# A change to a kernel

A Trainium2 kernel in Tile for eight cores. Each change is traced through the code before it is run; then its result is given, and at the end why.

## The inputs

From the reference program:

~~~python
D_MODEL = 2048
BATCH = 1
SEQ = 256
DEPTH = 1
PLE_DIM = 256
EPS = 1e-6
SSM_WIDTH = D_MODEL // 2
SSM_GROUP = 16
SSM_GROUPS = SSM_WIDTH // SSM_GROUP
SSM_STATE = 64
DT_MIN = 1e-3
DT_MAX = 1e-1
N_HEADS = 8
N_KV_HEADS = 2
HEAD_DIM = 128
ATTN_WIDTH = N_HEADS * HEAD_DIM
Q_LORA_RANK = 512
IDX_HEADS = 16
IDX_DIM = 64
TOPK_MAX = 256
Q_BLOCK = 128
IN_SIZES = (SSM_WIDTH, SSM_WIDTH, Q_LORA_RANK, N_KV_HEADS * HEAD_DIM, N_KV_HEADS * HEAD_DIM,
            ATTN_WIDTH, IDX_DIM, IDX_HEADS, D_MODEL, D_MODEL)
IN_WIDTH = sum(IN_SIZES)
kernel_name = "hybrid_s5_dsa_gated_block"
~~~

The reference program's inputs, by name, type and shape, before any split over the cores:

~~~text
x: bfloat16 [1, 256, 2048]
p: bfloat16 [1, 1, 256, 256]
g_mix: bfloat16 [1, 2048]
w_in: bfloat16 [1, 2048, 8272]
g_q: bfloat16 [1, 512]
w_uq: bfloat16 [1, 512, 1024]
w_uq_idx: bfloat16 [1, 512, 1024]
g_kidx: bfloat16 [1, 64]
a_re: bfloat16 [1, 64, 64]
a_im: bfloat16 [1, 64, 64]
log_dt: bfloat16 [1, 64]
b_re: bfloat16 [1, 64, 64, 16]
b_im: bfloat16 [1, 64, 64, 16]
c_re: bfloat16 [1, 64, 16, 64]
c_im: bfloat16 [1, 64, 16, 64]
d_skip: bfloat16 [1, 1024]
w_glu: bfloat16 [1, 1024, 2048]
w_ssm_out: bfloat16 [1, 1024, 2048]
w_attn_out: bfloat16 [1, 1024, 2048]
w_o: bfloat16 [1, 2048, 2048]
g_ple: bfloat16 [1, 2048]
w_ple_gate: bfloat16 [1, 2048, 2048]
w_ple: bfloat16 [1, 256, 2048]
g_ple_post: bfloat16 [1, 2048]
g_final: bfloat16 [2048]
~~~

## The kernel

This version passes the check below. Parts that the changes do not touch are left out, as marked.

~~~python
from concourse import mybir
import concourse.bass as bass
BF = mybir.dt.bfloat16
F32 = mybir.dt.float32
I32 = mybir.dt.int32
AF = mybir.ActivationFunctionType
OP = mybir.AluOpType
AX = mybir.AxisListType
ET = mybir.EngineType
EPS = 1e-6
MAGIC = 12582912.0
BIG = 1.0e30
MARK = -3.0e38
TWO_PI = 6.283185
G8 = [list(range(8))]
MESH = ("core_a", "core_b", "hbm")
def input_shard_spec():
    return {
        "x": (None, None, MESH),
        "a_re": (None, MESH, None),
        "a_im": (None, MESH, None),
        "log_dt": (None, MESH),
# ... lines 23 to 35 left out
    }
def kernel(tc, ins, outs):
    with tc.manual_schedule(engines={ET.PE, ET.Activation, ET.DVE, ET.Pool, ET.SP}):
        body(tc, ins, outs)
def body(tc, ins, outs):
    nc = tc.nc
    out = outs[0]
    V, S, P, T, Q = nc.vector, nc.scalar, nc.gpsimd, nc.tensor, nc.sync
    pid = nc.partition_id()
    group = {}
    def open_group(outs_, n):
        cm_ = tc.collective(replica_groups=G8, shared_outs=outs_, sems=n)
        cc = cm_.__enter__()
        group.update(cm=cm_, cc=cc, sems=list(cc.sems))
    def close_group():
        group["cm"].__exit__(None, None, None)
    def exchange(dst, src, **kw):
        cc, r = group["cc"], group["sems"].pop(0)
        inc = cc.remote_dma_broadcast_einops(dst, src, remote_sem=r, **kw)
        cc.wait_inc(r, inc, acquire=[dst])
    def allgather(dst, src):
        exchange(dst, src, repeat="R p f -> S p R f")
    def gate(dma, after):
        tc.add_manual_dep(dma.ins, after.ins.name,
                          mybir.DependencyInfo(mybir.DependencyClass.Sync, mybir.DependencyReason.DATA),
                          reason="dma order")
        return dma
    with tc.sbuf_pool(name="sb", bufs=1) as sb, tc.psum_pool(name="ps", bufs=6) as psp, \
            tc.psum_pool(name="pl", bufs=1) as psl:
        def ps(shape, dt=F32, name="ps"):
            return psp.tile(shape, dt, name=name, tag="ps")
        def sbt(shape, dt, name, tag=None):
            return sb.tile(shape, dt, name=name, tag=tag or name)
        winv = ins["w_in"][0].rearrange("(k p) n -> p k n", p=128)
        xs = sbt([128, 2, 256], BF, "xs")
        Q.dma_start(out=xs[:], in_=ins["x"][0].rearrange("(a p) f -> p a f", p=128))
# ... lines 72 to 74 left out
        S.dma_start(out=ldt[:], in_=ins["log_dt"][0].rearrange("(t g) -> t g", g=2))
        S.dma_start(out=prg[:], in_=ins["g_mix"][0].rearrange("(k p) -> k p", p=128))
        S.dma_start(out=pra[0:4, :], in_=ins["a_re"][0].rearrange("(t g) n -> t (g n)", g=2))
        S.dma_start(out=pra[4:8, :], in_=ins["a_im"][0].rearrange("(t g) n -> t (g n)", g=2))
        prq = sbt([4, 128], BF, "prq")
        S.dma_start(out=prq[:], in_=ins["g_q"][0].rearrange("(k p) -> k p", p=128))
# ... lines 81 to 86 left out
        Q.dma_start(out=crn[:, 0], in_=ins["c_re"][0].rearrange("g c n -> (g c) n"))
        Q.dma_start(out=crn[:, 1], in_=ins["c_im"][0].rearrange("g c n -> (g c) n"))
        brn = sbt([128, 2, 4, 16], BF, "brn")
        Q.dma_start(out=brn[:, 0], in_=ins["b_re"][0].rearrange("(t g) n c -> (g n) t c", g=2))
        Q.dma_start(out=brn[:, 1], in_=ins["b_im"][0].rearrange("(t g) n c -> (g n) t c", g=2))
        wk = sbt([128, 16, 80], BF, "wk")
        Q.dma_start(out=wk[:], in_=winv[:, :, 4096:4176])
        prb = sbt([8, 128], BF, "prb")
        V.memset(prb[:], 0.0)
        Q.dma_start(out=prb[4:5, 0:64], in_=ins["g_kidx"][0:1, :])
        Q.dma_start(out=prb[5:6, :], in_=ins["d_skip"][0:1, :])
        Q.dma_start(out=prb[6:8, :], in_=ins["g_ple"][0].rearrange("(k p) -> k p", p=128))
        wuqi = sbt([128, 4, 128], BF, "wuqi")
        Q.dma_start(out=wuqi[:], in_=ins["w_uq_idx"][0].rearrange("(k p) n -> p k n", p=128)[:, :, bass.ds(pid * 128, 128)])
        wuq = sbt([128, 4, 128], BF, "wuq")
        Q.dma_start(out=wuq[:], in_=ins["w_uq"][0].rearrange("(k p) n -> p k n", p=128)[:, :, bass.ds(pid * 128, 128)])
        xts = [sbt([128, 8, 256], BF, "xt0", "B"), sbt([128, 8, 256], BF, "xt1")]
        ssg = sbt([128, 8, 2], F32, "ssg")
        e1 = sbt([128, 8, 256], BF, "e1")
        e1l = sbt([128, 8, 256], BF, "e1l")
        kf = sbt([128, 8, 32], F32, "kf")
        e1q = sbt([128, 5, 8, 32], BF, "e1q")
        e2 = sbt([128, 8, 256], BF, "e2")
        ez = sbt([128, 8, 32], BF, "ez")
# ... lines 111 to 114 left out
        expo = sbt([128, 2], F32, "expo")
        V.memset(expo[:], -0.5)
        warm = sbt([128, 2], F32, "warm")
        S.activation(warm[:], expo[:], AF.Exp)
        onesf = sbt([128, 128], F32, "onesf")
# ... lines 120 to 122 left out
        P.affine_select(out=idf[:], in_=onesf[:], pattern=[[-1, 128]], compare_op=OP.is_equal,
                        fill=0.0, base=0, channel_multiplier=1)
        V.memset(onesb[:], 1.0)
        idb = sbt([128, 128], BF, "idb")
# ... lines 127 to 131 left out
        bd = sbt([128, 2, 4, 4, 2, 16], BF, "bd")
        kd = sbt([128, 3, 128], BF, "kd")
        sel4 = sbt([128, 32], F32, "sel4")
# ... lines 135 to 141 left out
        P.affine_select(out=m01[:], in_=m01[:], pattern=[[1, 480]], compare_op=OP.is_gt,
                        fill=0.0, base=-224, channel_multiplier=-1)
# ... lines 144 to 150 left out
        V.tensor_reduce(par[:].unsqueeze(2), onec[:].rearrange("p (t g) -> p g t", g=2), AX.X, OP.add)
        def junk(n):
            j_ps = ps([128, 512])
            for _ in range(n):
                T.matmul(j_ps[:], lhsT=onesb[:, 0:128], rhs=onesb[:], start=True, stop=True)
        def rsqrt_mean(dst, ssq, n, tmp):
            V.tensor_scalar(tmp, ssq, 1.0 / n, EPS, OP.mult, OP.add)
            P.tensor_tensor(dst, tmp, expo[:, 0:tmp.shape[1]], OP.pow)
# ... lines 159 to 172 left out
        gmix = sbt([128, 16], F32, "gmix")
# ... lines 174 to 182 left out
        are, aim = gmc[:, 0:4], gmc[:, 4:8]
# ... lines 184 to 190 left out
        ag = sbt([128, 276], F32, "ag")
        xh = sbt([128, 16, 256], BF, "xh")
        wqs = sbt([128, 2, 2, 8, 128], BF, "wqs", "wga")
        sn = sbt([128, 2, 276], F32, "sn")
        gall = sbt([128, 8], F32, "gall")
        grole = sbt([128, 1], F32, "grole")
        kfs = sbt([128, 32], F32, "kfs")
        V.memset(gall[:], 1.0)
        V.memset(kfs[:], 0.0)
        V.tensor_copy(gall[:, 0:4], gmc[:, 12:16])
        V.tensor_copy(grole[:], gall[:, bass.ds(pid, 1)])
        for j in range(4):
            if j == 0:
                S.activation(dt_[:], gmc[:, 8:12], AF.Exp)
                P.tensor_mul(th, dt_[:], aim)
                P.tensor_mul(lam, dt_[:], are)
                P.tensor_scalar(kk4, th, 0.15915494309189535, MAGIC, OP.mult, OP.add)
                P.tensor_mul(lamj[:], jv[:], lam.unsqueeze(1).to_broadcast([128, 5, 4]))
                P.tensor_scalar(kk4, kk4, MAGIC, None, OP.subtract)
# ... lines 210 to 236 left out
        q_ps = psl.tile([128, 256], F32, name="q_ps", tag="l")
# ... lines 238 to 245 left out
        rst = sbt([128, 2], F32, "rst")
        def own(kk):
            V.tensor_mul(xof[:, kk], xts[kk][:, :, bass.ds(pid * 32, 32)], gm2[:, kk].unsqueeze(2).to_broadcast([128, 8, 32]))
        V.tensor_scalar(tr[:], tu[:], MAGIC, MAGIC, OP.add, OP.subtract)
# ... lines 250 to 254 left out
        for g in range(2):
            P.tensor_scalar(cd[:, :, g, :], crn[:], par[:, g:g + 1], None, OP.mult)
        S.activation(sn[:, 1, :], ag[:], AF.Sin, scale=0.5 * TWO_PI)
        S.activation(sn[:, 0, :], ag[:], AF.Sin, scale=-TWO_PI)
        P.tensor_mul(dr, are, den)
        P.tensor_mul(di, aim, den)
        S.copy(xo[:, 0], xof[:])
        e1s = sbt([128, 2, 256], BF, "e1s")
        V.tensor_scalar(e1s[:, 0, :], q_ps[:], grole[:], None, OP.mult)
        allgather(e1[:], e1s[:, 0, :])
        g_e1 = V.scalar_tensor_tensor(e1s[:, 1, :], q_ps[:], grole[:], e1s[:, 0, :], OP.mult, OP.subtract)
        allgather(e1l[:], e1s[:, 1, :])
        V.tensor_reduce(ssx[:].unsqueeze(2), ssg[:].rearrange("p r a -> p a r"), AX.X, OP.add)
        rsqrt_mean(rst[:], ssx[:], 2048.0, rtmp[:])
        magt = sbt([128, 4, 64], F32, "magt")
        P.tensor_copy(magt[:], mg5[:, 4, :].unsqueeze(2).to_broadcast([128, 4, 64]))
        P.memset(magt[:, :, 0:1], 0.0)
        V.tensor_sub(xo[:, 1], xof[:], xo[:, 0])
        dg = sbt([128, 2, 128], F32, "dg")
# ... lines 274 to 285 left out
        pc = sbt([128, 8], F32, "pc")
# ... lines 287 to 293 left out
        for a in range(2):
            T.matmul(rb_ps[:, a * 128:(a + 1) * 128], lhsT=onesf[:], rhs=dg[:, a, :], start=True, stop=True)
        kr = sbt([32, 80], F32, "kr")
        ksc = sbt([32, 4], F32, "ksc")
        S.activation(jk[0:32, 0:64], k_ps[:, 0:64], AF.Square, accum_out=ksc[:, 0:1])
        S.copy(kr[:], k_ps[:])
        rbc = sbt([128, 256], F32, "rbc")
        S.copy(rbc[:], rb_ps[:])
        junk(3)
        cn = sbt([128, 276], F32, "cn")
        pw = sbt([128, 2, 5, 4], F32, "pw")
        V.scalar_tensor_tensor(cn[:], sn[:, 1, :], -2.0, sn[:, 1, :], OP.mult, OP.mult)
        V.tensor_mul(pw[:, 1], mg5[:], sn[:, 0, 0:20].rearrange("p (j t) -> p j t", j=5))
        V.tensor_copy(pc[:], pb_ps[:])
        V.scalar_tensor_tensor(pw[:, 0], cn[:, 0:20].rearrange("p (j t) -> p j t", j=5), 1.0, mg5[:], OP.add, OP.mult)
        V.tensor_scalar(nr, pw[:, 0, 1, :], 1.0, None, OP.subtract)
        fre = sbt([128, 2, 4], F32, "fre")
        ai_ = pw[:, 1, 1, :]
        V.tensor_mul(ta, ai_, dr)
        V.tensor_copy(ksc[:, 1:2], ro_ps[:])
# ... lines 314 to 322 left out
        cv = sbt([128, 2, 4, 4, 32], BF, "cv")
        def pwb(i, w):
            return pw[:, i, 0:4, :].unsqueeze(3).to_broadcast([128, 4, 4, w])
        def ctb(i):
            return cT[:, i].unsqueeze(1).to_broadcast([128, 4, 4, 32])
        P.tensor_tensor(ksc[:, 3:4], ksc[:, 2:3], expo[0:32, 0:1], OP.pow)
        P.tensor_mul(cm[:, 0], pwb(0, 32), ctb(0))
        f0 = fre[:, 0].unsqueeze(2).to_broadcast([128, 4, 16])
        f1 = fre[:, 1].unsqueeze(2).to_broadcast([128, 4, 16])
        bb = sbt([128, 2, 4, 16], F32, "bb")
        bt = sbt([128, 2, 4, 16], F32, "bt")
        V.tensor_mul(bt[:, 0], brn[:, 1], f1)
        V.tensor_mul(bt[:, 1], brn[:, 0], f1)
        V.tensor_mul(bb[:, 0], brn[:, 0], f0)
        V.tensor_mul(bb[:, 1], brn[:, 1], f0)
        kdg = sbt([32, 32], F32, "kdg")
        V.tensor_scalar(kdg[:], idf[0:32, 0:32], ksc[:, 3:4], ksc[:, 1:2], OP.mult, OP.mult)
        kn_ps = ps([80, 32])
        T.matmul(kn_ps[:], lhsT=kr[:], rhs=kdg[:], start=True, stop=True)
        junk(2)
        V.tensor_sub(bb[:, 0], bb[:, 0], bt[:, 0])
        V.tensor_add(bb[:, 1], bb[:, 1], bt[:, 1])
        V.tensor_scalar(kfs[0:64, :], kn_ps[0:64, :], pc[0:64, 4:5], None, OP.mult)
        wi = sbt([16, 32], F32, "wi")
        V.tensor_copy(wi[:], kn_ps[64:80, :])
        allgather(kf[:], kfs[:])
        wu = sbt([128, 16, 128], BF, "wu")
        gate(Q.dma_start(out=wu[:], in_=winv[:, :, bass.ds(pid * 128, 128)]), g_e1)
        bm = sbt([128, 4, 4, 4, 16], F32, "bm")
        def bbb(i):
            return bb[:, i].unsqueeze(1).to_broadcast([128, 4, 4, 16])
        P.tensor_mul(cm[:, 1], pwb(1, 32), ctb(2))
        V.tensor_mul(bm[:, 2], pwb(0, 16), bbb(1))
        V.tensor_mul(bm[:, 3], pwb(1, 16), bbb(0))
        V.tensor_mul(bm[:, 0], pwb(0, 16), bbb(0))
        V.tensor_mul(bm[:, 1], pwb(1, 16), bbb(1))
        P.tensor_add(cv[:, 0], cm[:, 0], cm[:, 1])
        for k in range(4):
            S.activation(xh[:, k, :], xts[k % 2][:, k // 2, :], AF.Copy, scale=gmix[:, k:k + 1])
        e1qs = sbt([128, 5, 256], BF, "e1qs")
        S.activation(e1qs[:, 4, :], q_ps[:], AF.Square)
        qqs = []
        for w in (wuqi, wuq):
            qq = ps([128, 256])
            for k in range(4):
                T.matmul(qq[:], lhsT=w[:, k, :], rhs=e1[:, k, :], start=(k == 0), stop=False)
            qqs.append(qq)
        for w, qq in zip((wuqi, wuq), qqs):
            for k in range(4):
                T.matmul(qq[:], lhsT=w[:, k, :], rhs=e1l[:, k, :], start=False, stop=(k == 3))
        for n in range(2):
            S.copy(e1qs[:, 2 * n, :], qqs[n][:])
            g_q = V.tensor_sub(e1qs[:, 2 * n + 1, :], qqs[n][:], e1qs[:, 2 * n, :])
        exchange(e1q[:], e1qs[:], rearrange="R p x (S r) -> S p x R r")
        for g in range(2):
            lo, hi = 64 * g, 64 * g + 64
            P.tensor_add(bd[lo:hi, 1, :, :, g, :], bm[lo:hi, 2], bm[lo:hi, 3])
            V.tensor_sub(bd[lo:hi, 0, :, :, g, :], bm[lo:hi, 0], bm[lo:hi, 1])
        kf2 = kf[:].rearrange("p r t -> p (r t)")
        kx = sbt([128, 2, 256], BF, "kx")
        S.copy(kx[0:64, 0, :], kf2[0:64, :])
        V.tensor_sub(kx[0:64, 1, :], kf2[0:64, :], kx[0:64, 0, :])
        S.copy(kx[64:128, 0, :], kx[0:64, 0, :])
        V.tensor_copy(kx[64:128, 1, :], kx[0:64, 1, :])
        for k in range(4, 16):
            if k < 10:
                S.activation(xh[:, k, :], xts[k % 2][:, k // 2, :], AF.Copy, scale=gmix[:, k:k + 1])
            else:
                V.tensor_scalar(xh[:, k, :], xts[k % 2][:, k // 2, :], gmix[:, k:k + 1], None, OP.mult)
        tab = sbt([128, 2, 4, 64], BF, "tab")
        V.tensor_scalar(tab[:, 0], cn[:, 20:276].rearrange("p (t k) -> p t k", t=4), 1.0, None, OP.add)
        V.tensor_copy(tab[:, 1], sn[:, 0, 20:276].rearrange("p (t k) -> p t k", t=4))
        wsel_ps = ps([128, 4])
        for j in range(4):
            rhs = idf[0:16, 0:16].rearrange("p (b j a) -> p j a b", b=2, j=4)[:, j]
            T.matmul(wsel_ps[32 * j:32 * j + 32, :].rearrange("p (a b) -> p a b", a=2), lhsT=wi[:], rhs=rhs, start=True, stop=True)
        wsel = sbt([128, 4], F32, "wsel")
        V.tensor_copy(wsel[:], wsel_ps[:])
        wred = sbt([128, 4, 32], F32, "wred")
        for m in range(4):
            V.tensor_scalar(wred[:, m, :], sel4[:], wsel[:, m:m + 1], None, OP.mult)
        dd = sbt([128, 128], BF, "dd")
        V.tensor_scalar(dd[:], idb[:], pc[:, 5:6], None, OP.mult)
        bT = sbt([128, 2, 4, 128], BF, "bT")
        for i in range(2):
            bT_ps = ps([128, 4, 128], BF)
            for j in range(4):
                T.transpose(bT_ps[:, j, :], bd[:, i, j].rearrange("p t g c -> p (t g c)"), idb[:])
            S.copy(bT[:, i], bT_ps[:])
        u_ps = ps([128, 256])
        for k in range(16):
            T.matmul(u_ps[:], lhsT=wu[:, k, :], rhs=xh[:, k, :], start=(k == 0), stop=(k == 15))
        P.tensor_mul(cm[:, 2], pwb(1, 32), ctb(1))
        P.tensor_mul(cm[:, 3], pwb(0, 32), ctb(2))
        P.tensor_add(cv[:, 1], cm[:, 2], cm[:, 3])
        kc = sbt([128, 2, 256], F32, "kc")
        kh = sbt([128, 2, 2, 256], BF, "kh")
        P.tensor_add(kc[:], e1[:, 4:6, :], e1l[:, 4:6, :])
        P.tensor_mul(kc[:], kc[:], rbc[:].unsqueeze(1).to_broadcast([128, 2, 256]))
        wza = sbt([128, 16, 128], BF, "wza")
        wzs = sbt([128, 16, 128], BF, "wzs", "wu")
        gate(Q.dma_start(out=wza[:], in_=winv[:, :, bass.ds(pid * 128 + 3072, 128)]), g_q)
        Q.dma_start(out=wzs[:], in_=winv[:, :, bass.ds(pid * 128 + 1024, 128)])
        pr = sbt([128, 2, 256], BF, "pr")
        Q.dma_start(out=pr[:], in_=ins["p"][0, 0].rearrange("(a p) f -> p a f", p=128))
        wple = sbt([128, 2, 256], BF, "wple")
        Q.dma_start(out=wple[:], in_=ins["w_ple"][0].rearrange("(k p) n -> p k n", p=128))
        grow = sbt([1, 2, 256], BF, "grow")
        Q.dma_start(out=grow[:, 0, :], in_=ins["g_ple_post"][0:1, :])
        Q.dma_start(out=grow[:, 1, :], in_=ins["g_final"].rearrange("(o f) -> o f", o=1))
        wglu = sbt([128, 8, 2, 128], BF, "wglu")
        gluv = ins["w_glu"][0].rearrange("(k p) n -> p k n", p=128)
        for i in range(2):
            Q.dma_start(out=wglu[:, :, i, :], in_=gluv[:, :, bass.ds(pid * 128 + 1024 * i, 128)])
        wgs = sbt([128, 16, 256], BF, "wgs")
        Q.dma_start(out=wgs[:], in_=winv[:, :, bass.ds(pid * 256 + 4176, 256)])
        wga = sbt([128, 16, 256], BF, "wga")
        wso = sbt([128, 8, 256], BF, "wso", "bm")
        wao = sbt([128, 8, 256], BF, "wao")
        wo = sbt([128, 16, 256], BF, "wo", "D")
        Q.dma_start(out=wso[:], in_=ins["w_ssm_out"][0].rearrange("(k p) n -> p k n", p=128))
        Q.dma_start(out=wga[:], in_=winv[:, :, bass.ds(pid * 256 + 6224, 256)])
        ub = sbt([128, 256], BF, "ub")
        V.tensor_mul(ub[:], u_ps[:], rbc[:])
        bu = sbt([128, 2, 4, 64], BF, "bu")
        u4 = ub[:].rearrange("p (k i) -> p i k", i=4)
        for t in range(4):
            b_ps = ps([128, 2, 64])
            for i in range(2):
                for j in range(4):
                    T.matmul(b_ps[:, i, :], lhsT=bT[32 * t:32 * t + 32, i, 3 - j, :], rhs=u4[32 * t:32 * t + 32, j, :],
                             start=(j == 0), stop=(j == 3), tile_position=(32 * t, 0))
            S.copy(bu[:, :, t, :], b_ps[:])
        kt_ps = ps([128, 3, 32])
        for tau in range(3):
            for t in range(4):
                for i in range(2):
                    T.matmul(kt_ps[32 * t:32 * t + 32, tau, :], lhsT=bd[:, i, tau, t].rearrange("p g c -> p (g c)"),
                             rhs=cv[:, i, 0, t, :], start=(i == 0), stop=(i == 1), tile_position=(0, 32 * t))
        for t in range(4):
            S.copy(kd[32 * t:32 * t + 32, :, 32 * t:32 * t + 32], kt_ps[32 * t:32 * t + 32])
        rel = sbt([128, 4, 256], F32, "rel")
        for a in range(2):
            r_ps = ps([128, 2, 256])
            lo, hi = 64 * a, 64 * a + 64
            for b in range(2):
                for n, (qa, ka) in enumerate([(0, 0), (1, 0), (0, 1)]):
                    T.matmul(r_ps[:, b, :], lhsT=e1q[lo:hi, qa, 4 * b:4 * b + 4, :].rearrange("p h r -> p (h r)"),
                             rhs=kx[lo:hi, ka, :], start=(n == 0), stop=(n == 2), tile_position=(lo, 0))
            S.activation(rel[:, 2 * a:2 * a + 2, :], r_ps[:], AF.Relu)
        sc_ps = ps([32, 256])
        for m in range(4):
            T.matmul(sc_ps[:], lhsT=wred[:, m, :], rhs=rel[:, m, :], start=(m == 0), stop=(m == 3))
        S.activation(warm[:], expo[:], AF.Tanh)
        V.tensor_add(kd[:, 0, :], kd[:, 0, :], dd[:])
        rt = sbt([128, 4, 4, 64], BF, "rt")
        vr = sbt([128, 2, 4, 64], BF, "vr")
        sc = sbt([128, 2, 4, 64], BF, "sc")
        hh = sbt([128, 2, 4, 64], BF, "hh")
        V.tensor_mul(rt[:, 0], tab[:, 0], bu[:, 0])
        V.tensor_mul(rt[:, 1], tab[:, 1], bu[:, 1])
        V.tensor_mul(rt[:, 2], tab[:, 0], bu[:, 1])
        V.tensor_add(vr[:, 0], rt[:, 0], rt[:, 1])
        V.tensor_mul(rt[:, 3], tab[:, 1], bu[:, 0])
        V.tensor_sub(vr[:, 1], rt[:, 2], rt[:, 3])
        for i in range(2):
            V.tensor_tensor_scan(sc[:, i].rearrange("p t f -> p (t f)"), magt[:].rearrange("p t f -> p (t f)"),
                                 vr[:, i].rearrange("p t f -> p (t f)"), 0.0, OP.mult, OP.add)
        V.tensor_mul(rt[:, 2], tab[:, 1], sc[:, 0])
        P.tensor_mul(rt[:, 0], tab[:, 0], sc[:, 0])
        V.tensor_mul(rt[:, 3], tab[:, 0], sc[:, 1])
        P.tensor_mul(rt[:, 1], tab[:, 1], sc[:, 1])
        P.tensor_sub(hh[:, 0], rt[:, 0], rt[:, 1])
        V.tensor_add(hh[:, 1], rt[:, 2], rt[:, 3])
        S.copy(kh[:, 0], kc[:])
        P.tensor_sub(kh[:, 1], kc[:], kh[:, 0])
        csum = sbt([128, 32], F32, "csum")
        csr = sbt([128, 2, 4, 32], F32, "csr")
        cs_ps = psl.tile([128, 2], F32, name="cs_ps", tag="l")
        qrs = sbt([128, 4], F32, "qrs")
        lsc = sbt([128, 1], F32, "lsc")
        V.tensor_reduce(csum[:].unsqueeze(2), e1q[:, 4, 0:4, :].rearrange("p k r -> p r k"), AX.X, OP.add)
        V.tensor_copy(csr[:, 0], csum[:].unsqueeze(1).to_broadcast([128, 4, 32]))
        V.tensor_copy(csr[:, 1], rbc[:, bass.ds(pid * 32, 32)].unsqueeze(1).to_broadcast([128, 4, 32]))
        for i in range(2):
            T.matmul(cs_ps[:, i:i + 1], lhsT=csr[:, i].rearrange("p j r -> p (j r)"), rhs=onesf[:, 0:1], start=True, stop=True)
        wrk = sbt([32, 256], F32, "wrk")
        V.scalar_tensor_tensor(wrk[:], nc01[:], -BIG, sc_ps[:], OP.mult, OP.add)
        def proj(w, c0, kr=range(16), pp_=None):
            pp_ = pp_ or ps([128, 256])
            for k in kr:
                T.matmul(pp_[:], lhsT=w[:, k, c0:c0 + 128], rhs=xh[:, k, :], start=(k == 0), stop=(k == 15))
            return pp_
        za = sbt([128, 256], F32, "za")
        zat = sbt([128, 256], F32, "zat")
        zs = sbt([128, 256], F32, "zs")
        zst = sbt([128, 256], F32, "zst")
        zab = sbt([128, 256], BF, "zab")
        yh = sbt([128, 256], F32, "yh")
        y2 = sbt([128, 256], F32, "y2")
        yb = sbt([128, 256], BF, "yb")
        gbc = sbt([128, 2, 256], F32, "gbc")
        ppT = sbt([128, 2, 256], BF, "ppT")
        ef = sbt([128, 2, 256], F32, "ef")
        esq = sbt([128, 2], F32, "esq")
        zp = {}
        tb = sbt([128, 256], F32, "tb")
        ysb = sbt([128, 256], BF, "ysb")
        vt = sbt([128, 2, 2, 128], BF, "vt")
        y_ps = psl.tile([128, 256], F32, name="y_ps", tag="y")
        def y_out():
            yv4 = y_ps[:].rearrange("p (k i) -> p i k", i=4)
            for r in range(4):
                m = (r + 1) % 4
                if r == 3:
                    T.matmul(yv4[:, r, :], lhsT=dd[:], rhs=u4[:, r, :], start=True, stop=False, skip_group_check=True)
                else:
                    for tau in range(r + 1):
                        T.matmul(yv4[:, r, :], lhsT=kd[:, tau, :], rhs=u4[:, r - tau, :], start=(tau == 0), stop=False, skip_group_check=True)
                for t in range(4):
                    for i in range(2):
                        o_ = yv4[32 * t:32 * t + 32, r, 1:64] if r < 3 else yv4[32 * t:32 * t + 32, r, :]
                        rh = hh[:, i, t, 0:63] if r < 3 else hh[:, i, t, :]
                        T.matmul(o_, lhsT=cv[:, i, m, t, :], rhs=rh, start=False, stop=(i == 1),
                                 tile_position=(0, 32 * t), skip_group_check=True)
        def v_out():
            for g in range(2):
                v_ps = ps([128, 2, 128], BF)
                for kb in range(2):
                    T.transpose(v_ps[:, kb, :], e1[:, 6 + g, kb * 128:(kb + 1) * 128], idb[:])
                for kb in range(2):
                    S.activation(vt[:, g, kb, :], v_ps[:, kb, :], AF.Copy, scale=rst[:, kb:kb + 1])
        def ple():
            gp_ps = ps([128, 512])
            T.matmul(gp_ps[:], lhsT=onesb[0:1, 0:128], rhs=grow[:].rearrange("o a f -> o (a f)"), start=True, stop=True)
            S.copy(gbc[:].rearrange("p a f -> p (a f)"), gp_ps[:])
            pT_ps = ps([128, 2, 256], BF)
            for k in range(2):
                for a in range(2):
                    T.transpose(pT_ps[:, k, a * 128:(a + 1) * 128], pr[:, a, k * 128:(k + 1) * 128], idb[:])
            S.copy(ppT[:], pT_ps[:])
        def ple_e():
            for a in range(2):
                e_ps = ps([128, 256])
                for k in range(2):
                    T.matmul(e_ps[:], lhsT=ppT[:, k, a * 128:(a + 1) * 128], rhs=wple[:, k, :], start=(k == 0), stop=(k == 1))
                S.activation(jk[:], e_ps[:], AF.Square, accum_out=esq[:, a:a + 1])
                S.copy(ef[:, a, :], e_ps[:])
                P.tensor_mul(ef[:, a, :], ef[:, a, :], gbc[:, 0, :])
        def top0():
            V.tensor_scalar(qrs[:, 0:1], cs_ps[:, 1:2], 1.0 / 128.0, None, OP.mult)
            V.tensor_mul(qrs[:, 1:2], qrs[:, 0:1], qrs[:, 0:1])
            V.scalar_tensor_tensor(qrs[:, 1:2], cs_ps[:, 0:1], 1.0 / 512.0, qrs[:, 1:2], OP.mult, OP.mult)
            V.tensor_scalar(qrs[:, 1:2], qrs[:, 1:2], EPS, None, OP.add)
            P.tensor_tensor(qrs[:, 2:3], qrs[:, 1:2], expo[:, 0:1], OP.pow)
            ple()
            zp["za"] = proj(wza, 0)
            S.copy(za[:], zp["za"][:])
            y_out()
            S.activation(y2[:], y_ps[:], AF.Square)
            S.activation(yh[:], y_ps[:], AF.Copy, scale=0.5)
            S.activation(y2[:], y2[:], AF.Copy, bias=1.0, scale=0.044715)
            P.tensor_mul(za[:], za[:], rbc[:])
            P.tensor_mul(y2[:], y2[:], yh[:])
            S.activation(zat[:], za[:], AF.Tanh, scale=0.5)
            S.activation(y2[:], y2[:], AF.Tanh, scale=2.0 * 0.7978845608028654)
        def top1():
            v_out()
            ple_e()
        def top2():
            zp["zs"] = proj(wzs, 0)
            S.copy(zs[:], zp["zs"][:])
        def top3():
            V.scalar_tensor_tensor(lsc[:], qrs[:, 2:3], 128.0 ** -0.5, qrs[:, 0:1], OP.mult, OP.mult)
            zp["g0"] = proj(wgs, 0)
        def top4():
            V.scalar_tensor_tensor(zab[:], zat[:], 1.0, za[:], OP.add, OP.mult)
            exchange(ez[:], zab[:], rearrange="R p (S r) -> S p R r")
        def top5():
            g_y = V.scalar_tensor_tensor(yb[:], y2[:], 1.0, yh[:], OP.add, OP.mult)
            allgather(e2[:], yb[:])
            gate(Q.dma_start(out=wao[:], in_=ins["w_attn_out"][0].rearrange("(k p) n -> p k n", p=128)), g_y)
            Q.dma_start(out=wo[:], in_=ins["w_o"][0].rearrange("(k p) n -> p k n", p=128))
            P.tensor_mul(zs[:], zs[:], rbc[:])
            S.activation(zst[:], zs[:], AF.Tanh, scale=0.5)
            allgather(eag[:], esq[:])
        def top6():
            pass
        def top7():
            V.scalar_tensor_tensor(zs[:], zst[:], 1.0, zs[:], OP.add, OP.mult)
        fill = [top0, top1, top2, top3, top4, top5, top6, top7]
        m8 = sbt([32, 8, 8], F32, "m8")
        for i in range(8):
# ... lines 616 to 655 left out
        for g in range(2):
# ... lines 657 to 662 left out
            for kb in range(2):
                T.matmul(o_ps[:], lhsT=vt[:, g, kb, :], rhs=pT[:, g, kb, :], start=(kb == 0), stop=(kb == 1))
            o_pss.append(o_ps)
        proj(wgs, 128, range(3, 16), g1_ps)
        z0_ps = proj(wga, 0)
        for g in range(2):
            g_o = V.tensor_mul(of[:, 4 * g:4 * g + 4, :].rearrange("p h r -> p (h r)"), o_pss[g][:],
                               ez[:, 4 * g:4 * g + 4, :].rearrange("p h r -> p (h r)"))
        allgather(e3b[:].rearrange("p c h r -> p c (h r)"), of[:].rearrange("p h r -> p (h r)"))
        z1_ps = proj(wga, 128)
        for i, g_ps in enumerate((zp["g0"], g1_ps)):
            V.tensor_mul(gz[:, i, :], g_ps[:], rbc[:])
            S.activation(gs[:, i, :], gz[:, i, :], AF.Tanh, scale=0.5)
        for i, z_ps in enumerate((z0_ps, z1_ps)):
            V.tensor_mul(gz[:, 2 + i, :], z_ps[:], rbc[:])
            S.activation(ga[:, i, :], gz[:, 2 + i, :], AF.Tanh, scale=0.5)
        close_group()
        os_ = sbt([128, 2, 2, 128], F32, "os_")
# ... lines 681 to 715 left out
        gate(Q.dma_start(out=wpg[:], in_=ins["w_ple_gate"][0].rearrange("(k p) n -> p k n", p=128)), g_m[1])
# ... lines 717 to 759 left out
~~~

## The check

Each version is built for the chip and then run in the instruction-level simulator with its race detector on. The run must end, and the outputs must be finite and agree with the reference within bounds. A version can fail by a data race, a semaphore race, a deadlock, NaN or inf, wrong values, a read of memory that it has not written, or a refusal by the build. The simulator fills memory that was never written with NaN and refuses most reads of bytes that still belong to an earlier tile. Tile gives a tile its slot at its first write; tiles of one tag take their slots in the order in which the code first writes them, while other ready work may be reordered; a deadlock over slots is found when the kernel is built. The race detector takes semaphore waits and drains, with what follows from them, as order. Queue order serves between TensorE's matmuls and transposes, except in the row-tile case below; on another engine it does not order a compute instruction's write after an earlier compute instruction's read, whatever the distance. It also counts as data races, when nothing orders them, two engines on one PSUM bank and 32-partition quadrant, reads included; two matmuls from different row tiles of one tiling mode into one bank and quadrant; and two Pool instructions in which different Q7 cores both read or both write the same 16 partitions, the cores being counted from each operand's start partition. A wait on an engine's compute instruction covers its earlier compute instructions. Most reads of SBUF or PSUM bytes last written under another tensor's name are refused, padding included.

## Change 1, to the kernel above

~~~diff
--- before.py
+++ after.py
@@ -196,7 +196,6 @@
         grole = sbt([128, 1], F32, "grole")
         kfs = sbt([128, 32], F32, "kfs")
         V.memset(gall[:], 1.0)
-        V.memset(kfs[:], 0.0)
         V.tensor_copy(gall[:, 0:4], gmc[:, 12:16])
         V.tensor_copy(grole[:], gall[:, bass.ds(pid, 1)])
         for j in range(4):
@@ -259,11 +258,13 @@
         P.tensor_mul(dr, are, den)
         P.tensor_mul(di, aim, den)
         S.copy(xo[:, 0], xof[:])
+        e1qs = sbt([128, 5, 256], BF, "e1qs")
         e1s = sbt([128, 2, 256], BF, "e1s")
         V.tensor_scalar(e1s[:, 0, :], q_ps[:], grole[:], None, OP.mult)
         allgather(e1[:], e1s[:, 0, :])
         g_e1 = V.scalar_tensor_tensor(e1s[:, 1, :], q_ps[:], grole[:], e1s[:, 0, :], OP.mult, OP.subtract)
         allgather(e1l[:], e1s[:, 1, :])
+        S.activation(e1qs[:, 4, :], q_ps[:], AF.Square)
         V.tensor_reduce(ssx[:].unsqueeze(2), ssg[:].rearrange("p r a -> p a r"), AX.X, OP.add)
         rsqrt_mean(rst[:], ssx[:], 2048.0, rtmp[:])
         magt = sbt([128, 4, 64], F32, "magt")
@@ -299,14 +300,30 @@
         S.copy(kr[:], k_ps[:])
         rbc = sbt([128, 256], F32, "rbc")
         S.copy(rbc[:], rb_ps[:])
-        junk(3)
+        junk(1)
+        qqs = []
+        for w in (wuqi, wuq):
+            qq = ps([128, 256])
+            for k in range(4):
+                T.matmul(qq[:], lhsT=w[:, k, :], rhs=e1[:, k, :], start=(k == 0), stop=False)
+            qqs.append(qq)
+        for w, qq in zip((wuqi, wuq), qqs):
+            for k in range(4):
+                T.matmul(qq[:], lhsT=w[:, k, :], rhs=e1l[:, k, :], start=False, stop=(k == 3))
         cn = sbt([128, 276], F32, "cn")
         pw = sbt([128, 2, 5, 4], F32, "pw")
         V.scalar_tensor_tensor(cn[:], sn[:, 1, :], -2.0, sn[:, 1, :], OP.mult, OP.mult)
         V.tensor_mul(pw[:, 1], mg5[:], sn[:, 0, 0:20].rearrange("p (j t) -> p j t", j=5))
         V.tensor_copy(pc[:], pb_ps[:])
         V.scalar_tensor_tensor(pw[:, 0], cn[:, 0:20].rearrange("p (j t) -> p j t", j=5), 1.0, mg5[:], OP.add, OP.mult)
+        tab = sbt([128, 2, 4, 64], BF, "tab")
+        S.copy(tab[:, 1], sn[:, 0, 20:276].rearrange("p (t k) -> p t k", t=4))
+        S.activation(tab[:, 0], cn[:, 20:276].rearrange("p (t k) -> p t k", t=4), AF.Copy, bias=1.0)
         V.tensor_scalar(nr, pw[:, 0, 1, :], 1.0, None, OP.subtract)
+        dd = sbt([128, 128], BF, "dd")
+        V.tensor_scalar(dd[:], idb[:], pc[:, 5:6], None, OP.mult)
+        for k in range(8, 11):
+            V.tensor_scalar(xh[:, k, :], xts[k % 2][:, k // 2, :], gmix[:, k:k + 1], None, OP.mult)
         fre = sbt([128, 2, 4], F32, "fre")
         ai_ = pw[:, 1, 1, :]
         V.tensor_mul(ta, ai_, dr)
@@ -331,6 +348,8 @@
         f1 = fre[:, 1].unsqueeze(2).to_broadcast([128, 4, 16])
         bb = sbt([128, 2, 4, 16], F32, "bb")
         bt = sbt([128, 2, 4, 16], F32, "bt")
+        for k in range(11, 16):
+            V.tensor_scalar(xh[:, k, :], xts[k % 2][:, k // 2, :], gmix[:, k:k + 1], None, OP.mult)
         V.tensor_mul(bt[:, 0], brn[:, 1], f1)
         V.tensor_mul(bt[:, 1], brn[:, 0], f1)
         V.tensor_mul(bb[:, 0], brn[:, 0], f0)
@@ -339,7 +358,6 @@
         V.tensor_scalar(kdg[:], idf[0:32, 0:32], ksc[:, 3:4], ksc[:, 1:2], OP.mult, OP.mult)
         kn_ps = ps([80, 32])
         T.matmul(kn_ps[:], lhsT=kr[:], rhs=kdg[:], start=True, stop=True)
-        junk(2)
         V.tensor_sub(bb[:, 0], bb[:, 0], bt[:, 0])
         V.tensor_add(bb[:, 1], bb[:, 1], bt[:, 1])
         V.tensor_scalar(kfs[0:64, :], kn_ps[0:64, :], pc[0:64, 4:5], None, OP.mult)
@@ -357,23 +375,14 @@
         V.tensor_mul(bm[:, 0], pwb(0, 16), bbb(0))
         V.tensor_mul(bm[:, 1], pwb(1, 16), bbb(1))
         P.tensor_add(cv[:, 0], cm[:, 0], cm[:, 1])
-        for k in range(4):
+        for k in range(2):
             S.activation(xh[:, k, :], xts[k % 2][:, k // 2, :], AF.Copy, scale=gmix[:, k:k + 1])
-        e1qs = sbt([128, 5, 256], BF, "e1qs")
-        S.activation(e1qs[:, 4, :], q_ps[:], AF.Square)
-        qqs = []
-        for w in (wuqi, wuq):
-            qq = ps([128, 256])
-            for k in range(4):
-                T.matmul(qq[:], lhsT=w[:, k, :], rhs=e1[:, k, :], start=(k == 0), stop=False)
-            qqs.append(qq)
-        for w, qq in zip((wuqi, wuq), qqs):
-            for k in range(4):
-                T.matmul(qq[:], lhsT=w[:, k, :], rhs=e1l[:, k, :], start=False, stop=(k == 3))
         for n in range(2):
             S.copy(e1qs[:, 2 * n, :], qqs[n][:])
             g_q = V.tensor_sub(e1qs[:, 2 * n + 1, :], qqs[n][:], e1qs[:, 2 * n, :])
         exchange(e1q[:], e1qs[:], rearrange="R p x (S r) -> S p x R r")
+        for k in range(2, 8):
+            S.activation(xh[:, k, :], xts[k % 2][:, k // 2, :], AF.Copy, scale=gmix[:, k:k + 1])
         for g in range(2):
             lo, hi = 64 * g, 64 * g + 64
             P.tensor_add(bd[lo:hi, 1, :, :, g, :], bm[lo:hi, 2], bm[lo:hi, 3])
@@ -383,15 +392,7 @@
         S.copy(kx[0:64, 0, :], kf2[0:64, :])
         V.tensor_sub(kx[0:64, 1, :], kf2[0:64, :], kx[0:64, 0, :])
         S.copy(kx[64:128, 0, :], kx[0:64, 0, :])
-        V.tensor_copy(kx[64:128, 1, :], kx[0:64, 1, :])
-        for k in range(4, 16):
-            if k < 10:
-                S.activation(xh[:, k, :], xts[k % 2][:, k // 2, :], AF.Copy, scale=gmix[:, k:k + 1])
-            else:
-                V.tensor_scalar(xh[:, k, :], xts[k % 2][:, k // 2, :], gmix[:, k:k + 1], None, OP.mult)
-        tab = sbt([128, 2, 4, 64], BF, "tab")
-        V.tensor_scalar(tab[:, 0], cn[:, 20:276].rearrange("p (t k) -> p t k", t=4), 1.0, None, OP.add)
-        V.tensor_copy(tab[:, 1], sn[:, 0, 20:276].rearrange("p (t k) -> p t k", t=4))
+        S.copy(kx[64:128, 1, :], kx[0:64, 1, :])
         wsel_ps = ps([128, 4])
         for j in range(4):
             rhs = idf[0:16, 0:16].rearrange("p (b j a) -> p j a b", b=2, j=4)[:, j]
@@ -399,19 +400,30 @@
         wsel = sbt([128, 4], F32, "wsel")
         V.tensor_copy(wsel[:], wsel_ps[:])
         wred = sbt([128, 4, 32], F32, "wred")
-        for m in range(4):
-            V.tensor_scalar(wred[:, m, :], sel4[:], wsel[:, m:m + 1], None, OP.mult)
-        dd = sbt([128, 128], BF, "dd")
-        V.tensor_scalar(dd[:], idb[:], pc[:, 5:6], None, OP.mult)
+        V.tensor_mul(wred[:], sel4[:].unsqueeze(1).to_broadcast([128, 4, 32]), wsel[:].unsqueeze(2).to_broadcast([128, 4, 32]))
         bT = sbt([128, 2, 4, 128], BF, "bT")
         for i in range(2):
             bT_ps = ps([128, 4, 128], BF)
             for j in range(4):
                 T.transpose(bT_ps[:, j, :], bd[:, i, j].rearrange("p t g c -> p (t g c)"), idb[:])
             S.copy(bT[:, i], bT_ps[:])
-        u_ps = ps([128, 256])
-        for k in range(16):
-            T.matmul(u_ps[:], lhsT=wu[:, k, :], rhs=xh[:, k, :], start=(k == 0), stop=(k == 15))
+        rel = sbt([128, 4, 256], F32, "rel")
+        for a in range(2):
+            r_ps = ps([128, 2, 256])
+            lo, hi = 64 * a, 64 * a + 64
+            for b in range(2):
+                for n, (qa, ka) in enumerate([(0, 0), (1, 0), (0, 1)]):
+                    T.matmul(r_ps[:, b, :], lhsT=e1q[lo:hi, qa, 4 * b:4 * b + 4, :].rearrange("p h r -> p (h r)"),
+                             rhs=kx[lo:hi, ka, :], start=(n == 0), stop=(n == 2), tile_position=(lo, 0))
+            S.activation(rel[:, 2 * a:2 * a + 2, :], r_ps[:], AF.Relu)
+        u_ps = psl.tile([128, 256], F32, name="u_ps", tag="y")
+        for k in range(8):
+            T.matmul(u_ps[:], lhsT=wu[:, k, :], rhs=xh[:, k, :], start=(k == 0), stop=False)
+        sc_ps = ps([32, 256])
+        for m in range(4):
+            T.matmul(sc_ps[:], lhsT=wred[:, m, :], rhs=rel[:, m, :], start=(m == 0), stop=(m == 3))
+        for k in range(8, 16):
+            T.matmul(u_ps[:], lhsT=wu[:, k, :], rhs=xh[:, k, :], start=False, stop=(k == 15))
         P.tensor_mul(cm[:, 2], pwb(1, 32), ctb(1))
         P.tensor_mul(cm[:, 3], pwb(0, 32), ctb(2))
         P.tensor_add(cv[:, 1], cm[:, 2], cm[:, 3])
@@ -420,7 +432,7 @@
         P.tensor_add(kc[:], e1[:, 4:6, :], e1l[:, 4:6, :])
         P.tensor_mul(kc[:], kc[:], rbc[:].unsqueeze(1).to_broadcast([128, 2, 256]))
         wza = sbt([128, 16, 128], BF, "wza")
-        wzs = sbt([128, 16, 128], BF, "wzs", "wu")
+        wzs = sbt([128, 16, 128], BF, "wzs")
         gate(Q.dma_start(out=wza[:], in_=winv[:, :, bass.ds(pid * 128 + 3072, 128)]), g_q)
         Q.dma_start(out=wzs[:], in_=winv[:, :, bass.ds(pid * 128 + 1024, 128)])
         pr = sbt([128, 2, 256], BF, "pr")
@@ -438,74 +450,23 @@
         Q.dma_start(out=wgs[:], in_=winv[:, :, bass.ds(pid * 256 + 4176, 256)])
         wga = sbt([128, 16, 256], BF, "wga")
         wso = sbt([128, 8, 256], BF, "wso", "bm")
-        wao = sbt([128, 8, 256], BF, "wao")
+        wao = sbt([128, 8, 256], BF, "wao", "wu")
         wo = sbt([128, 16, 256], BF, "wo", "D")
         Q.dma_start(out=wso[:], in_=ins["w_ssm_out"][0].rearrange("(k p) n -> p k n", p=128))
         Q.dma_start(out=wga[:], in_=winv[:, :, bass.ds(pid * 256 + 6224, 256)])
+        S.activation(warm[:], expo[:], AF.Tanh)
         ub = sbt([128, 256], BF, "ub")
-        V.tensor_mul(ub[:], u_ps[:], rbc[:])
         bu = sbt([128, 2, 4, 64], BF, "bu")
         u4 = ub[:].rearrange("p (k i) -> p i k", i=4)
-        for t in range(4):
-            b_ps = ps([128, 2, 64])
-            for i in range(2):
-                for j in range(4):
-                    T.matmul(b_ps[:, i, :], lhsT=bT[32 * t:32 * t + 32, i, 3 - j, :], rhs=u4[32 * t:32 * t + 32, j, :],
-                             start=(j == 0), stop=(j == 3), tile_position=(32 * t, 0))
-            S.copy(bu[:, :, t, :], b_ps[:])
-        kt_ps = ps([128, 3, 32])
-        for tau in range(3):
-            for t in range(4):
-                for i in range(2):
-                    T.matmul(kt_ps[32 * t:32 * t + 32, tau, :], lhsT=bd[:, i, tau, t].rearrange("p g c -> p (g c)"),
-                             rhs=cv[:, i, 0, t, :], start=(i == 0), stop=(i == 1), tile_position=(0, 32 * t))
-        for t in range(4):
-            S.copy(kd[32 * t:32 * t + 32, :, 32 * t:32 * t + 32], kt_ps[32 * t:32 * t + 32])
-        rel = sbt([128, 4, 256], F32, "rel")
-        for a in range(2):
-            r_ps = ps([128, 2, 256])
-            lo, hi = 64 * a, 64 * a + 64
-            for b in range(2):
-                for n, (qa, ka) in enumerate([(0, 0), (1, 0), (0, 1)]):
-                    T.matmul(r_ps[:, b, :], lhsT=e1q[lo:hi, qa, 4 * b:4 * b + 4, :].rearrange("p h r -> p (h r)"),
-                             rhs=kx[lo:hi, ka, :], start=(n == 0), stop=(n == 2), tile_position=(lo, 0))
-            S.activation(rel[:, 2 * a:2 * a + 2, :], r_ps[:], AF.Relu)
-        sc_ps = ps([32, 256])
-        for m in range(4):
-            T.matmul(sc_ps[:], lhsT=wred[:, m, :], rhs=rel[:, m, :], start=(m == 0), stop=(m == 3))
-        S.activation(warm[:], expo[:], AF.Tanh)
-        V.tensor_add(kd[:, 0, :], kd[:, 0, :], dd[:])
         rt = sbt([128, 4, 4, 64], BF, "rt")
         vr = sbt([128, 2, 4, 64], BF, "vr")
         sc = sbt([128, 2, 4, 64], BF, "sc")
         hh = sbt([128, 2, 4, 64], BF, "hh")
-        V.tensor_mul(rt[:, 0], tab[:, 0], bu[:, 0])
-        V.tensor_mul(rt[:, 1], tab[:, 1], bu[:, 1])
-        V.tensor_mul(rt[:, 2], tab[:, 0], bu[:, 1])
-        V.tensor_add(vr[:, 0], rt[:, 0], rt[:, 1])
-        V.tensor_mul(rt[:, 3], tab[:, 1], bu[:, 0])
-        V.tensor_sub(vr[:, 1], rt[:, 2], rt[:, 3])
-        for i in range(2):
-            V.tensor_tensor_scan(sc[:, i].rearrange("p t f -> p (t f)"), magt[:].rearrange("p t f -> p (t f)"),
-                                 vr[:, i].rearrange("p t f -> p (t f)"), 0.0, OP.mult, OP.add)
-        V.tensor_mul(rt[:, 2], tab[:, 1], sc[:, 0])
-        P.tensor_mul(rt[:, 0], tab[:, 0], sc[:, 0])
-        V.tensor_mul(rt[:, 3], tab[:, 0], sc[:, 1])
-        P.tensor_mul(rt[:, 1], tab[:, 1], sc[:, 1])
-        P.tensor_sub(hh[:, 0], rt[:, 0], rt[:, 1])
-        V.tensor_add(hh[:, 1], rt[:, 2], rt[:, 3])
-        S.copy(kh[:, 0], kc[:])
-        P.tensor_sub(kh[:, 1], kc[:], kh[:, 0])
         csum = sbt([128, 32], F32, "csum")
         csr = sbt([128, 2, 4, 32], F32, "csr")
-        cs_ps = psl.tile([128, 2], F32, name="cs_ps", tag="l")
+        cs_ps = psl.tile([128, 2], F32, name="cs_ps", tag="y")
         qrs = sbt([128, 4], F32, "qrs")
         lsc = sbt([128, 1], F32, "lsc")
-        V.tensor_reduce(csum[:].unsqueeze(2), e1q[:, 4, 0:4, :].rearrange("p k r -> p r k"), AX.X, OP.add)
-        V.tensor_copy(csr[:, 0], csum[:].unsqueeze(1).to_broadcast([128, 4, 32]))
-        V.tensor_copy(csr[:, 1], rbc[:, bass.ds(pid * 32, 32)].unsqueeze(1).to_broadcast([128, 4, 32]))
-        for i in range(2):
-            T.matmul(cs_ps[:, i:i + 1], lhsT=csr[:, i].rearrange("p j r -> p (j r)"), rhs=onesf[:, 0:1], start=True, stop=True)
         wrk = sbt([32, 256], F32, "wrk")
         V.scalar_tensor_tensor(wrk[:], nc01[:], -BIG, sc_ps[:], OP.mult, OP.add)
         def proj(w, c0, kr=range(16), pp_=None):
@@ -529,16 +490,15 @@
         tb = sbt([128, 256], F32, "tb")
         ysb = sbt([128, 256], BF, "ysb")
         vt = sbt([128, 2, 2, 128], BF, "vt")
-        y_ps = psl.tile([128, 256], F32, name="y_ps", tag="y")
+        y_ps = psl.tile([128, 256], F32, name="y_ps", tag="l")
         def y_out():
             yv4 = y_ps[:].rearrange("p (k i) -> p i k", i=4)
             for r in range(4):
                 m = (r + 1) % 4
-                if r == 3:
-                    T.matmul(yv4[:, r, :], lhsT=dd[:], rhs=u4[:, r, :], start=True, stop=False, skip_group_check=True)
-                else:
+                T.matmul(yv4[:, r, :], lhsT=dd[:], rhs=u4[:, r, :], start=True, stop=False, skip_group_check=True)
+                if r < 3:
                     for tau in range(r + 1):
-                        T.matmul(yv4[:, r, :], lhsT=kd[:, tau, :], rhs=u4[:, r - tau, :], start=(tau == 0), stop=False, skip_group_check=True)
+                        T.matmul(yv4[:, r, :], lhsT=kd[:, tau, :], rhs=u4[:, r - tau, :], start=False, stop=False, skip_group_check=True)
                 for t in range(4):
                     for i in range(2):
                         o_ = yv4[32 * t:32 * t + 32, r, 1:64] if r < 3 else yv4[32 * t:32 * t + 32, r, :]
@@ -568,46 +528,89 @@
                     T.matmul(e_ps[:], lhsT=ppT[:, k, a * 128:(a + 1) * 128], rhs=wple[:, k, :], start=(k == 0), stop=(k == 1))
                 S.activation(jk[:], e_ps[:], AF.Square, accum_out=esq[:, a:a + 1])
                 S.copy(ef[:, a, :], e_ps[:])
-                P.tensor_mul(ef[:, a, :], ef[:, a, :], gbc[:, 0, :])
+        def chunks():
+            V.tensor_mul(ub[:], u_ps[:], rbc[:])
+            for t in range(4):
+                b_ps = ps([128, 2, 64])
+                for i in range(2):
+                    for j in range(4):
+                        T.matmul(b_ps[:, i, :], lhsT=bT[32 * t:32 * t + 32, i, 3 - j, :], rhs=u4[32 * t:32 * t + 32, j, :],
+                                 start=(j == 0), stop=(j == 3), tile_position=(32 * t, 0))
+                S.copy(bu[:, :, t, :], b_ps[:])
+            kt_ps = ps([128, 3, 32])
+            for tau in range(3):
+                for t in range(4):
+                    for i in range(2):
+                        T.matmul(kt_ps[32 * t:32 * t + 32, tau, :], lhsT=bd[:, i, tau, t].rearrange("p g c -> p (g c)"),
+                                 rhs=cv[:, i, 0, t, :], start=(i == 0), stop=(i == 1), tile_position=(0, 32 * t))
+            for t in range(4):
+                S.copy(kd[32 * t:32 * t + 32, :, 32 * t:32 * t + 32], kt_ps[32 * t:32 * t + 32])
+        def scan_a():
+            V.tensor_mul(rt[:, 0], tab[:, 0], bu[:, 0])
+            V.tensor_mul(rt[:, 1], tab[:, 1], bu[:, 1])
+            V.tensor_mul(rt[:, 2], tab[:, 0], bu[:, 1])
+            V.tensor_add(vr[:, 0], rt[:, 0], rt[:, 1])
+            V.tensor_mul(rt[:, 3], tab[:, 1], bu[:, 0])
+            V.tensor_sub(vr[:, 1], rt[:, 2], rt[:, 3])
+        def scan_b():
+            for i in range(2):
+                V.tensor_tensor_scan(sc[:, i].rearrange("p t f -> p (t f)"), magt[:].rearrange("p t f -> p (t f)"),
+                                     vr[:, i].rearrange("p t f -> p (t f)"), 0.0, OP.mult, OP.add)
+            V.tensor_mul(rt[:, 2], tab[:, 1], sc[:, 0])
+            P.tensor_mul(rt[:, 0], tab[:, 0], sc[:, 0])
+            V.tensor_mul(rt[:, 3], tab[:, 0], sc[:, 1])
+            P.tensor_mul(rt[:, 1], tab[:, 1], sc[:, 1])
+            P.tensor_sub(hh[:, 0], rt[:, 0], rt[:, 1])
+            V.tensor_add(hh[:, 1], rt[:, 2], rt[:, 3])
+        def qstat():
+            V.tensor_reduce(csum[:].unsqueeze(2), e1q[:, 4, 0:4, :].rearrange("p k r -> p r k"), AX.X, OP.add)
+            V.tensor_copy(csr[:, 0], csum[:].unsqueeze(1).to_broadcast([128, 4, 32]))
+            V.tensor_copy(csr[:, 1], rbc[:, bass.ds(pid * 32, 32)].unsqueeze(1).to_broadcast([128, 4, 32]))
+            for i in range(2):
+                T.matmul(cs_ps[:, i:i + 1], lhsT=csr[:, i].rearrange("p j r -> p (j r)"), rhs=onesf[:, 0:1], start=True, stop=True)
         def top0():
+            chunks()
+            zp["za"] = proj(wza, 0)
+            S.copy(za[:], zp["za"][:])
+        def top1():
+            S.copy(kh[:, 0], kc[:])
+            zp["zs"] = proj(wzs, 0)
+            S.copy(zs[:], zp["zs"][:])
+            P.tensor_mul(za[:], za[:], rbc[:])
+            S.activation(zat[:], za[:], AF.Tanh, scale=0.5)
+            ple()
+        def top2():
+            scan_a()
+            v_out()
+            P.tensor_sub(kh[:, 1], kc[:], kh[:, 0])
+        def top3():
+            scan_b()
+            qstat()
+            ple_e()
+            y_out()
+            S.activation(y2[:], y_ps[:], AF.Square)
+            S.activation(yh[:], y_ps[:], AF.Copy, scale=0.5)
+            S.activation(y2[:], y2[:], AF.Copy, bias=1.0, scale=0.044715)
+        def top4():
             V.tensor_scalar(qrs[:, 0:1], cs_ps[:, 1:2], 1.0 / 128.0, None, OP.mult)
             V.tensor_mul(qrs[:, 1:2], qrs[:, 0:1], qrs[:, 0:1])
             V.scalar_tensor_tensor(qrs[:, 1:2], cs_ps[:, 0:1], 1.0 / 512.0, qrs[:, 1:2], OP.mult, OP.mult)
             V.tensor_scalar(qrs[:, 1:2], qrs[:, 1:2], EPS, None, OP.add)
             P.tensor_tensor(qrs[:, 2:3], qrs[:, 1:2], expo[:, 0:1], OP.pow)
-            ple()
-            zp["za"] = proj(wza, 0)
-            S.copy(za[:], zp["za"][:])
-            y_out()
-            S.activation(y2[:], y_ps[:], AF.Square)
-            S.activation(yh[:], y_ps[:], AF.Copy, scale=0.5)
-            S.activation(y2[:], y2[:], AF.Copy, bias=1.0, scale=0.044715)
-            P.tensor_mul(za[:], za[:], rbc[:])
+            V.scalar_tensor_tensor(zab[:], zat[:], 1.0, za[:], OP.add, OP.mult)
+            exchange(ez[:], zab[:], rearrange="R p (S r) -> S p R r")
             P.tensor_mul(y2[:], y2[:], yh[:])
-            S.activation(zat[:], za[:], AF.Tanh, scale=0.5)
             S.activation(y2[:], y2[:], AF.Tanh, scale=2.0 * 0.7978845608028654)
-        def top1():
-            v_out()
-            ple_e()
-        def top2():
-            zp["zs"] = proj(wzs, 0)
-            S.copy(zs[:], zp["zs"][:])
-        def top3():
+        def top5():
             V.scalar_tensor_tensor(lsc[:], qrs[:, 2:3], 128.0 ** -0.5, qrs[:, 0:1], OP.mult, OP.mult)
             zp["g0"] = proj(wgs, 0)
-        def top4():
-            V.scalar_tensor_tensor(zab[:], zat[:], 1.0, za[:], OP.add, OP.mult)
-            exchange(ez[:], zab[:], rearrange="R p (S r) -> S p R r")
-        def top5():
+        def top6():
             g_y = V.scalar_tensor_tensor(yb[:], y2[:], 1.0, yh[:], OP.add, OP.mult)
             allgather(e2[:], yb[:])
-            gate(Q.dma_start(out=wao[:], in_=ins["w_attn_out"][0].rearrange("(k p) n -> p k n", p=128)), g_y)
-            Q.dma_start(out=wo[:], in_=ins["w_o"][0].rearrange("(k p) n -> p k n", p=128))
             P.tensor_mul(zs[:], zs[:], rbc[:])
             S.activation(zst[:], zs[:], AF.Tanh, scale=0.5)
             allgather(eag[:], esq[:])
-        def top6():
-            pass
+            gate(Q.dma_start(out=wao[:], in_=ins["w_attn_out"][0].rearrange("(k p) n -> p k n", p=128)), g_y)
         def top7():
             V.scalar_tensor_tensor(zs[:], zst[:], 1.0, zs[:], OP.add, OP.mult)
         fill = [top0, top1, top2, top3, top4, top5, top6, top7]
@@ -669,6 +672,9 @@
             g_o = V.tensor_mul(of[:, 4 * g:4 * g + 4, :].rearrange("p h r -> p (h r)"), o_pss[g][:],
                                ez[:, 4 * g:4 * g + 4, :].rearrange("p h r -> p (h r)"))
         allgather(e3b[:].rearrange("p c h r -> p c (h r)"), of[:].rearrange("p h r -> p (h r)"))
+        for a in range(2):
+            P.tensor_mul(ef[:, a, :], ef[:, a, :], gbc[:, 0, :])
+        gate(Q.dma_start(out=wo[:], in_=ins["w_o"][0].rearrange("(k p) n -> p k n", p=128)), g_o)
         z1_ps = proj(wga, 128)
         for i, g_ps in enumerate((zp["g0"], g1_ps)):
             V.tensor_mul(gz[:, i, :], g_ps[:], rbc[:])
~~~

### Trace

1. The hunks, in order.
- `V.memset(kfs[:], 0.0)` is removed (SBUF `kfs`, [128, 32] F32).
- `e1qs` and its Square of `q_ps` move up, next to `e1s`.
- `junk(3)` becomes `junk(1)`, and both `qqs` matmul groups move up (PSUM tag "ps").
- `tab` moves up, onto the scalar engine; `dd` and `xh` 8..10 move up on the vector engine, and `xh` 11..15 before `bt`. `junk(2)` is removed.
- `xh` 0..1 stay ahead of the `e1q` exchange, 2..7 follow it; the last `kx` copy moves to the scalar engine.
- `wred` becomes one broadcast multiply; `rel`, `sc_ps` move ahead; `u_ps` takes "y" and is split 8 + 8 around `sc_ps`.
- `wzs` leaves tag "wu", `wao` joins it; `cs_ps` takes "y", `y_ps` takes "l".
- `y_out` starts each row with `dd`. `chunks`, `scan_a`, `scan_b`, `qstat` become functions, and `top0..top7` are reshuffled.
- The `ef` multiply and the `wo` load move behind the `e3b` gather.

2. `kfs`. Who writes partitions 64..127 before `allgather(kf[:], kfs[:])`? The remaining printed writer is `V.tensor_scalar(kfs[0:64, :], kn_ps[0:64, :], pc[0:64, 4:5], None, OP.mult)`: 64 partitions, 32 columns. The removed memset was the only printed write to 64..127. `sbt` gives `kfs` its own tag "kfs" in a pool with `bufs=1`, so no earlier tile supplies bytes under that name. The exchange sends `src` whole, `"R p f -> S p R f"` with p = 128. So 64 partitions x 32 x 4 = 8192 bytes per core are read without a write. The later readers, `kf2[0:64, :]`, use only the lower half, so no output depends on them. The read by the send itself remains, and the check lists a read of unwritten memory as a failure. This stays open as a finding.

3. `e1qs`. Row 4 is written from `q_ps` by the scalar engine while the vector engine also reads that bank for `e1s`. Is that a bank conflict? The Trainium skill's PSUM page says reads against reads on one bank and quadrant collide; here both accesses are to one PSUM tile, and the dependency tracker serializes two engines on one bank within a tensor. Rows 0..3 come from `qqs` before the exchange, so all five rows are written.

4. `qqs` and the "ps" slots. There are 6 slots. `k_ps`, `rb_ps`, `pb_ps`, `ro_ps`, one junk tile and two `qq` may be asked for together. Does the seventh wait on something behind it? `k_ps` is released by `S.copy(kr[:], k_ps[:])` and `rb_ps` by `S.copy(rbc[:], rb_ps[:])`, both earlier and independent of `qq`. `kn_ps` needs `kdg`, fed by `ksc` from `ro_ps`, not by `qq`. The `qq` groups wait for the `e1` and `e1l` gathers, already sent. Their group flags are True at k=0 of the first pass, False after, stop at k=3 of the second. No cycle on the printed lines; lines 314 to 322 are left out.

5. The moved elementwise work. `dd` reads `pc[:, 5:6]` after `V.tensor_copy(pc[:], pb_ps[:])`. `tab[:, 0]` computes cn + 1 by Copy with bias 1.0, a form already used for `y2`; `cn` is written first. `xh`: 8,9,10 and 11..15 on the vector engine, 0,1 and 2..7 on the scalar engine: sixteen indices, each once. `kx[64:128, 1]` is copied after `kx[0:64, 1]` is written. Each closes through tracked dependencies.

6. `wred`. `sel4` [128, 32] broadcast over 4 and `wsel` [128, 4] broadcast over 32 give [128, 4, 32]. Element (p, m, r) = sel4[p, r] * wsel[p, m], as the loop gave. Both inputs start at partition 0, so there is no mixed-quadrant pair.

7. `u_ps` and `sc_ps`. k=0 starts, k=7 leaves the group open, `sc_ps` runs its own start in a "ps" bank, then k=8..15 continue, stop at 15. Does the start of `sc_ps` clear bits of `u_ps`? The PSUM page limits the clear to the output's bank and quadrants; the tiles have different banks.

8. Tags "l" and "y". On "y", `u_ps` is followed by `cs_ps`, first written in `qstat` (top3); the last reader of `u_ps` is `V.tensor_mul(ub[:], u_ps[:], rbc[:])` in `chunks` (top0). On "l", `q_ps` is followed by `y_ps` in top3; its last printed reader is the moved Square. Banks total 6 + 2 = 8. First-write order agrees with release order.

9. `y_out`. For r=0 the order is now `dd` start, `kd[:, 0]` accumulate, eight column-tile matmuls; r=2 has `dd`, three `kd`, eight; r=3 has `dd`, eight. `dd` covers 128 partitions and all 64 columns of the row, so the bits are set before each add. The next row's start clears bits only after the previous row is finished. The old `kd[:, 0] += dd` is removed, so `dd` counts once per row.

10. `b_ps` row tiles. Each t has its own "ps" tile, so different row tiles do not share a live bank; reuse waits on `S.copy(bu[:, :, t, :], b_ps[:])`. `kt_ps` uses column tiles in disjoint quadrants.

11. SBUF slots and loads. `wao` is 8 x 256 x 2 = 4096 bytes, `wu` 16 x 128 x 2 = 4096; `wzs` gets its own 4096 as `wao` gives one up, so the total is unchanged. `wu` is last read by the `u_ps` matmuls, before `wao`, which is gated on `g_y`. `wo` is gated on `g_o`; other "D" tenants are in omitted lines.

12. Fill order. `scan_a` (top2) reads `bu` from top0; `scan_b` and `y_out` (top3) follow; `cs_ps` is read in top4, `lsc` is written in top5, `yb` in top6. Exchanges remain `ez`, `e2`, `eag` in trace order, so semaphores pop alike on all cores. `kh[:, 0]` in top1 precedes `kh[:, 1]` in top2. `ef` is multiplied after both of its halves and `gbc` exist; its readers are left out.

13. Weighing. Slots, banks, flags and semaphores close where printed. One fault does not: step 2, certain on every schedule, because the send covers 128 partitions and only 64 are written. The NaN bytes would land in `kf[64:128]`, which no printed line reads, so values alone would survive. The forecast is therefore a refusal at the send for reading never-written memory; the remaining doubt is whether a pure copy of such bytes is refused.

Verdict before the run: it reads memory that it has not written, or goes out of bounds (chance of passing: 20 in 100).

### Result

The version read memory that it had not written, or went out of bounds.

~~~text
concourse.bass_interp.WorkerFailure: Worker process crashed during simulation: 1 (exit code 1), 2 (exit code 1), 3 (exit code 1), 4 (exit code 1), 6 (exit code 1), 7 (exit code 1), 8 (exit code 1)
Worker 1 raised RuntimeError: Attempt to read data for sbuf tensor kfs_242 (id: 65) accessed memory that's partially uninitialized
(The other workers' errors are in this exception's `raised`, and on stderr.)
~~~

## Trying a fix

Step 2 found this fault. The `kfs_242` of the message is the tile `kfs`, [128, 32]: `allgather(kf[:], kfs[:])` sends all 128 partitions, and only `kfs[0:64, :]` is written once the memset is gone. A repair can write partitions 64..127 before the send; restoring the removed line does so.

~~~diff
--- before.py
+++ after.py
@@ -197,4 +197,5 @@
         kfs = sbt([128, 32], F32, "kfs")
         V.memset(gall[:], 1.0)
+        V.memset(kfs[:], 0.0)
         V.tensor_copy(gall[:, 0:4], gmc[:, 12:16])
         V.tensor_copy(grole[:], gall[:, bass.ds(pid, 1)])
~~~

The memset writes all 128 partitions of `kfs` on the vector engine, and the later write of `kfs[0:64, :]` follows it as a tracked dependency, so the send reads only written bytes. No slot or space total changes, since `kfs` already has its own tag. The risk is a second fault that the early stop hid: the new slot order on "l", "y" and "ps", the moved `wo` load on tag "D", or the reordered fill functions. Chance of passing: 77 in 100.

The patched version passed the check.

The pass confirms that the missing write of partitions 64 to 127 of `kfs` was the only fault the check meets here; the patched version was not run on a chip. The patch cures the read and gives up only the removed memset, one part of the change. A memset of `kfs[64:128, :]` alone would cover the same gap, though no run tested it. The other hunks passed together, and none was tested alone.

## Why change 1 failed

The deciding rule comes from the check's text, which lists a read of memory that the version has not written as a failure: most reads of never-written memory are refused, this send's included, whoever uses the bytes. Before the change the memset covered the whole tile ahead of the send.

On a chip the stale bytes would land in `kf[64:128]`. The printed readers of `kf` take `kf2[0:64, :]`, so by the printed code only the checker objects (not run on a chip).

The trace in hindsight. The forecast before the run was right, and step 2 decided it; its 8192 bytes recount. Step 11's sum holds: tag "wzs" adds 4096 bytes per partition and tag "wao" gives up 4096, so the total is unchanged. Step 9's "eight column-tile matmuls" recounts as 4 x 2.

The result settles step 13's doubt whether a pure copy of such bytes is refused. Steps 4, 11 and 12 left omitted lines open; the patched version, which differs from the failing one only by the memset, shows that the check meets no fault there.

To carry over. When a change removes a memset of a tile, compare the partitions and columns the remaining writers cover with those every later send or read of that tile names, even if the receiver ignores the rest.
